# A change to a kernel

A Trainium2 kernel in Tile for eight cores. Each change is traced through the code before it is run; then its result is given, and at the end why.

## The reference

~~~python
import jax, jax.numpy as jnp
from jax import lax
import numpy as np
D_MODEL = 2048
BATCH = 1
SEQ = 512
DEPTH = 1
CHUNK = 64
D_MIX = D_MODEL
D_CONV = D_MIX // 2
CONV_GROUPS = 8
CONV_WIDTH = 3
D_GLA_V = D_MIX - D_CONV
GLA_HEADS = 4
GLA_DV = D_GLA_V // GLA_HEADS
GLA_DK = GLA_DV // 2
D_GLA_K = GLA_HEADS * GLA_DK
GATE_RANK = 16
GATE_NORMALIZER = 16.0
D_FF = 4 * D_MODEL
EPS = 1e-6
IN_SIZES = (D_CONV, D_CONV, D_CONV, D_GLA_K, D_GLA_K, D_GLA_V, D_GLA_V, GATE_RANK)
D_IN = sum(IN_SIZES)
kernel_name = "hymba_conv_gla_sqrelu_block"
def rmsnorm(x, g):
    xf = x.astype(jnp.float32)
    y = xf * lax.rsqrt(jnp.mean(xf * xf, axis=-1, keepdims=True) + EPS)
    return (y * g.astype(jnp.float32)).astype(x.dtype)
def group_rms(x, groups):
    xf = x.astype(jnp.float32).reshape(x.shape[:-1] + (groups, x.shape[-1] // groups))
    xf = xf * lax.rsqrt(jnp.mean(xf * xf, axis=-1, keepdims=True) + EPS)
    return xf.reshape(x.shape)
def short_conv_mixer(b_gate, c_gate, h, conv_w, conv_g):
    seq = h.shape[1]
    u = c_gate * h
    up = jnp.pad(u, ((0, 0), (CONV_WIDTH - 1, 0), (0, 0)))
    conv = sum(up[:, k:k + seq, :] * conv_w[:, k] for k in range(CONV_WIDTH))
    y = b_gate * conv
    return (group_rms(y, CONV_GROUPS) * conv_g.astype(jnp.float32)).astype(h.dtype)
def gla_chunk_causal(q, k, v, log_a):
    bsz, seq, nh, dk = q.shape
    dv = v.shape[-1]
    nc = seq // CHUNK
    f32 = jnp.float32
    q = q.astype(f32).reshape(bsz, nc, CHUNK, nh, dk) * (dk ** -0.5)
    k = k.astype(f32).reshape(bsz, nc, CHUNK, nh, dk)
    v = v.astype(f32).reshape(bsz, nc, CHUNK, nh, dv)
    la = log_a.astype(f32).reshape(bsz, nc, CHUNK, nh, dk)
    b_cum = jnp.cumsum(la, axis=2)
    b_end = b_cum[:, :, -1:]
    k_dec = k * jnp.exp(b_end - b_cum)
    kv = jnp.einsum('bnshk,bnshv->bnhkv', k_dec, v)
    decay = jnp.exp(b_end[:, :, 0])
    def step(state, xs):
        q_c, dec_c, kv_c = xs
        state = dec_c[..., None] * state + kv_c
        o_c = jnp.einsum('bthk,bhkv->bthv', q_c, state)
        return state, o_c
    s0 = jnp.zeros((bsz, nh, dk, dv), f32)
    xs = (jnp.moveaxis(q, 1, 0), jnp.moveaxis(decay, 1, 0), jnp.moveaxis(kv, 1, 0))
    _, o = lax.scan(step, s0, xs)
    return jnp.moveaxis(o, 0, 1).reshape(bsz, seq, nh, dv)
def setup_float32(seed: int = 0) -> dict:
    key = jax.random.key(0)
    ks = jax.random.split(key, 14)
    f32 = jnp.float32
    nrm = lambda k, shape, s: jax.random.normal(k, shape, f32) * s
    gain = lambda k, shape: 1.0 + 0.02 * jax.random.normal(k, shape, f32)
    return {
        "x": jax.random.normal(ks[0], (BATCH, SEQ, D_MODEL), f32),
        "norm1_g": gain(ks[1], (DEPTH, D_MODEL)),
        "w_in": nrm(ks[2], (DEPTH, D_MODEL, D_IN), D_MODEL ** -0.5),
        "w_gate_up": nrm(ks[3], (DEPTH, GATE_RANK, D_GLA_K), GATE_RANK ** -0.5),
        "b_gate": nrm(ks[4], (DEPTH, D_GLA_K), 0.1),
        "conv_w": nrm(ks[5], (DEPTH, D_CONV, CONV_WIDTH), CONV_WIDTH ** -0.5),
        "conv_norm_g": gain(ks[6], (DEPTH, D_CONV)),
        "gla_norm_g": gain(ks[7], (DEPTH, GLA_DV)),
        "w_out": nrm(ks[8], (DEPTH, D_MIX, D_MODEL), D_MIX ** -0.5),
        "norm2_g": gain(ks[9], (DEPTH, D_MODEL)),
        "w_ff1": nrm(ks[10], (DEPTH, D_MODEL, D_FF), D_MODEL ** -0.5),
        "w_ff2": nrm(ks[11], (DEPTH, D_FF, D_MODEL), D_FF ** -0.5),
        "norm_f_g": gain(ks[12], (D_MODEL,)),
    }
def reference_float32(x, norm1_g, w_in, w_gate_up, b_gate, conv_w, conv_norm_g, gla_norm_g,
              w_out, norm2_g, w_ff1, w_ff2, norm_f_g):
    bsz, seq, _ = x.shape
    split_at = [int(i) for i in np.cumsum(IN_SIZES)[:-1]]
    for l in range(DEPTH):
        u = rmsnorm(x, norm1_g[l])
        z = u @ w_in[l]
        cb, cc, ch, q, k, v, og, a_low = jnp.split(z, split_at, axis=-1)
        y_conv = short_conv_mixer(cb, cc, ch, conv_w[l], conv_norm_g[l])
        log_a = jax.nn.log_sigmoid(a_low @ w_gate_up[l] + b_gate[l]) / GATE_NORMALIZER
        o = gla_chunk_causal(q.reshape(bsz, seq, GLA_HEADS, GLA_DK),
                             k.reshape(bsz, seq, GLA_HEADS, GLA_DK),
                             v.reshape(bsz, seq, GLA_HEADS, GLA_DV),
                             log_a.reshape(bsz, seq, GLA_HEADS, GLA_DK))
        o = o * lax.rsqrt(jnp.mean(o * o, axis=-1, keepdims=True) + EPS)
        o = o * gla_norm_g[l].astype(jnp.float32) * jax.nn.silu(
            og.astype(jnp.float32).reshape(bsz, seq, GLA_HEADS, GLA_DV))
        y_gla = o.reshape(bsz, seq, D_GLA_V).astype(x.dtype)
        y = jnp.concatenate([y_conv, y_gla], axis=-1)
        x = x + y @ w_out[l]
        h = rmsnorm(x, norm2_g[l])
        x = x + jnp.square(jax.nn.relu(h @ w_ff1[l])) @ w_ff2[l]
    return rmsnorm(x, norm_f_g)
_drawn_inputs = setup_float32
def setup_float32(seed=0):
    import zlib
    import numpy as np
    out = dict(_drawn_inputs(seed))
    spreads = {}
    factors = {'b_gate': 3.608,
     'conv_norm_g': 4.672,
     'gla_norm_g': 7.89,
     'norm2_g': 3.511,
     'norm_f_g': 2.913}
    for name, (base, spread) in spreads.items():
        noise = np.random.default_rng([zlib.crc32(name.encode()), seed]).standard_normal(out[name].shape)
        drawn = base * np.exp(spread * noise) if base else spread * noise
        out[name] = __import__('jax').numpy.asarray(drawn.astype(out[name].dtype))
    for name, factor in factors.items():
        out[name] = (out[name] * factor).astype(out[name].dtype)
    return out
def setup_inputs():
    return {k: jnp.asarray(v).astype(jnp.bfloat16) for k, v in setup_float32(0).items()}
def reference(**inputs):
    out = reference_float32(**{k: v.astype(jnp.float32) for k, v in inputs.items()})
    return jax.tree.map(lambda v: v.astype(jnp.bfloat16), out)
~~~

## The kernel

This version passes the check below. Parts that the changes do not touch are left out, as marked.

~~~python
# ... lines 1 to 10 stand in the diff
def input_shard_spec():
    return {
        "w_gate_up": (None, None, C4),
        "b_gate": (None, C4),
# ... lines 15 to 22 left out
def kernel(tc, ins, outs):
# ... lines 24 to 27 left out
    w_in = ins["w_in"][0].rearrange("(k p) n -> p k n", p=128)
    with tc.sbuf_pool(name="sb", bufs=1) as sb, tc.sbuf_pool(name="wk", bufs=2) as wk, tc.tile_pool(
        name="ps", bufs=1, space=bass.MemoryType.PSUM
    ) as pp:
        def bank(tag, bufs, dt=F32, n=512):
            return pp.tile([128, n], dt, name=tag, tag=tag, bufs=bufs)
        nc.scalar.preload_act_table_set("natural_log_exp_and_others")
        def share(tag, shape, name, dt=BF):
            return sb.tile(shape, dt, name=name, tag=tag)
        xs2 = share("x_0", [128, 2, 2048], "x0")
        xs = [xs2[:, i, :] for i in range(2)]
        x_b = sb.tile([128, 512], BF, name="x_b")
        w_qk = share("w2_0", [128, 2, 16, 128], "w_qk")
        w_v = share("w2_1", [128, 16, 256], "w_v")
        w_og = share("w2_2", [128, 16, 256], "w_og")
        w_a = sb.tile([128, 16, 32], BF, name="w_a")
        vec1 = sb.tile([16, 128], BF, name="vec1")
# ... lines 45 to 59 stand in the diff
        wz = sb.tile([128, 256], BF, name="wz")
        nc.vector.memset(wz[:], 0.0)
        nc.vector.memset(identz[:], 0.0)
        def fill_where_zero(t, pattern, base, cm, fill, n):
            g.affine_select(
                out=t, in_=t, pattern=pattern, base=base, channel_multiplier=cm, compare_op=OP.not_equal, fill=fill
            )
        fill_where_zero(ident[:], [[-1, 128]], 0, 1, 1.0, 128)
        col16 = sb.tile([128, 1], F32, name="col16")
# ... lines 69 to 71 left out
        def ldx(i, eng):
            for c in range(2):
                eng.dma_start(
                    out=xs[i][:, c * 1024 : c * 1024 + 1024], in_=x[i * 128 : (i + 1) * 128, c * 1024 : c * 1024 + 1024]
                )
        ldx(1, nc.scalar)
        nc.vector.memset(wg[:], 0.0)
        nc.vector.memset(w_a[:], 0.0)
        with tc.manual_schedule(engines={mybir.EngineType.SP}):
# ... lines 81 to 102 stand in the diff
        def ldb(out, in_):
            d = nc.sync.dma_start(out=out, in_=in_)
            if len(bulk) >= 3:
                after(d, bulk[-3])
            bulk.append(d)
# ... lines 108 to 126 left out
        def load_w2(f, gate=None):
            w2[f] = share(f"w2_{f}", [128, 2, 8, 256], f"w2_{f}")
            for j in range(2):
                for r in (0, 4):
                    d = ldb(w2[f][:, j, r : r + 4], w2_v[f, j, :, r : r + 4])
                    if gate and j + r == 0:
# ... lines 133 to 145 stand in the diff
        nc.vector.memset(ones_f[:], 1.0)
        nc.vector.memset(tri[:], 1.0 / 16)
        g.affine_select(
            out=tri[:], in_=tri[:], pattern=[[-1, 128]], base=0, channel_multiplier=1, compare_op=OP.is_gt, fill=0.0
        )
        g.memset(tri[64:128, 0:64], 0.0)
        nc.vector.memset(blk[:], 0.0)
# ... lines 153 to 160 stand in the diff
                out=bsum[:],
                in_=bsum[:],
                pattern=[[4 * sgn, 32], [0, 4]],
                base=base,
# ... lines 165 to 168 left out
        for j in range(1, 4):
            nc.gpsimd.tensor_copy(out=wg[32 * j : 32 * j + 16, :], in_=wg[0:16, :])
        cols = sb.tile([128, 22], F32, name="cols")
        cw = sb.tile([128, 2, 3], F32, name="cw")
        wps = bank("sm", 4)
# ... lines 174 to 186 stand in the diff
                replica_groups=groups, shared_outs=[dst], sems=1, stream=f"s{next(seq)}"
            ) as cc:
                (recv,) = cc.sems
                inc = cc.remote_dma_broadcast_einops(dst, src, remote_sem=recv, repeat=pattern)
                cc.wait_inc(recv, inc, acquire=[dst])
# ... lines 192 to 196 left out
        def half_b0():
            junk = wk.tile([128, 512], BF, name="junkb", tag="sq")
            ss = wk.tile([128, 1], F32, name="ssq")
            nc.scalar.activation(junk[:], x_b[:], ACT.Square, accum_out=ss[:])
            return ss
        def half_b1(ss):
# ... lines 203 to 248 stand in the diff
            for t in range(2):
                nc.tensor.matmul(ps[:, t * 128 : t * 128 + 128], ones_f[:], dgs[t][:], start=True, stop=True)
            nc.scalar.copy(Rb[:], ps)
        def tr_mm(i, tag):
            pss = []
# ... lines 254 to 262 left out
        def tr_ev(i, pss, kq, act=False):
# ... lines 264 to 278 left out
        def colblock(h, w, mid=None, at=8):
            ps = bank("mm", 4)[:, 0:256]
            for k in range(16):
                if k == at and mid:
# ... lines 283 to 293 stand in the diff
            return pss
        def evac(h, dst, ps, act):
            if h == 0:
                nc.vector.tensor_tensor(out=dst, in0=ps, in1=Rb[:], op=OP.mult)
            elif act:
                nc.scalar.copy(dst, ps)
            else:
                nc.vector.tensor_copy(out=dst, in_=ps)
        def t256(name):
            return wk.tile([128, 256], F32, name=name, tag="t256", bufs=12)
        def t512(name):
            return wk.tile([128, 2, 256], F32, name=name, tag="t512", bufs=2)
        def two(ap):
            return ap.rearrange("p (m t) -> p m t", m=2)
        wv2 = [w_v[:, :, 0:128], w_v[:, :, 128:256]]
        wo2 = [w_og[:, :, 0:128], w_og[:, :, 128:256]]
        qk_s = [sb.tile([128, 2, 256], BF, name=f"qk_s{h}") for h in range(2)]
        v_s = [sb.tile([128, 2, 256], BF, name=f"v_s{h}") for h in range(2)]
        ys = [sb.tile([128, 2, 512], BF, name=f"ys{h}") for h in range(2)]
        S = share("S_X1", [128, 8, 256], "S", F32)
        Sb = {}
        hi_v = pid_v // 4
        def do_v(h, m, mid=None, at=8):
            ps = colblock(h, wv2[m], mid, at)
            evac(h, v_s[h][:, m, :], ps, True)
        def do_qk(h, m, mid=None):
            ps = colblock(h, w_qk[:, m], mid)
# ... lines 321 to 326 stand in the diff
                    mm_u(
# ... lines 328 to 347 stand in the diff
            nc.scalar.activation(tmp[:], tmp[:], ACT.Ln, bias=1.0)
            st[h].update(la=la, G=G, tmp=tmp)
        def gla_la(h):
            la, G, tmp = (st[h][n] for n in ("la", "G", "tmp"))
            nc.vector.scalar_tensor_tensor(out=la[:], in0=G, scalar=0.0, in1=tmp[:], op0=OP.min, op1=OP.subtract)
        def gla_t(h):
            tp = bank("sm", 4, BF, 1024)
            for t in range(2):
                sl = slice(t * 128, t * 128 + 128)
                nc.tensor.transpose(tp[:, 384 * t : 384 * t + 128], qk_s[h][:, 1, sl], ident)
                for m in range(2):
                    nc.tensor.transpose(
                        tp[:, 384 * t + 128 * (m + 1) : 384 * t + 128 * (m + 2)], v_s[h][:, m, sl], ident
                    )
            tp3 = tp[:, 0:768].rearrange("p (t c) -> p t c", t=2)
            vt = wk.tile([128, 2, 256], BF, name="vt")
            nc.scalar.copy(vt[:], tp3[:, :, 128:384])
            st[h].update(vt=vt, tp3=tp3)
        def gla_d(h):
            la, tp3 = st[h]["la"], st[h]["tp3"]
            D = bank("sm", 4)
            nc.tensor.matmul(D[:, 0:256], tri[:], la[:], start=True, stop=True)
            for t in range(2):
                nc.tensor.matmul(
                    D[:, 256 + 2 * t : 258 + 2 * t], la[:, t * 128 : t * 128 + 128], blk[:], start=True, stop=True
                )
            ex = wk.tile([128, 260], F32, name="ex")
            nc.scalar.activation(ex[:], D[:, 0:260], ACT.Exp)
            kd = wk.tile([128, 2, 128], BF, name="kd")
            nc.vector.tensor_tensor(
                out=kd[:], in0=tp3[:, :, 0:128], in1=ex[:, 0:256].rearrange("p (t c) -> p t c", t=2), op=OP.mult
# ... lines 379 to 385 stand in the diff
                nc.tensor.matmul(
                    kvp[c % 2][:, c // 2 * 256 : c // 2 * 256 + 256],
                    kd[r0 : r0 + 64, c // 2, :],
                    vt[r0 : r0 + 64, c // 2, :],
# ... lines 390 to 395 stand in the diff
                src = kvp[c % 2][:, c // 2 * 256 : c // 2 * 256 + 256]
                if n == 0:
                    nc.vector.tensor_copy(out=S[:, 0, :], in_=src)
                else:
                    nc.vector.scalar_tensor_tensor(
# ... lines 401 to 403 left out
                        in1=src,
                        op0=OP.mult,
                        op1=OP.add,
                    )
                if c % 2:
# ... lines 409 to 422 stand in the diff
                    eng.tensor_tensor(
                        out=dst[:],
                        in0=U[:, m, o + j : o + j + 256],
                        in1=cw[:, m, j : j + 1].broadcast_to([128, 256]),
                        op=OP.mult,
# ... lines 428 to 443 left out
        def gla_o(h):
            op = bank("sm", 4)
            for c in range(4):
                for m in range(2):
                    nc.tensor.matmul(
                        op[:, m * 256 + c * 64 : m * 256 + c * 64 + 64],
                        st[h]["Sb"][:, c, m * 128 : m * 128 + 128],
                        qk_s[h][:, 0, c * 64 : c * 64 + 64],
                        start=True,
                        stop=True,
                    )
            sq = wk.tile([128, 2, 256], BF, name="osq", tag="sq")
            nc.scalar.activation(sq[:], two(op[:]), ACT.Square)
            st[h].update(op=op, osq=sq)
        def gla_n(h):
# ... lines 459 to 468 stand in the diff
                    in0=op[:, m * 256 : m * 256 + 256],
                    scalar=cols[:, 20 + m : 21 + m],
                    in1=ro[:],
                    op0=OP.mult,
                    op1=OP.mult,
                )
# ... lines 475 to 517 stand in the diff
        x1g = [sb.tile([128, 2, 256], BF, name=f"x1g{h}") for h in range(2)]
        x1r = [sb.tile([128, 2, 256], BF, name=f"x1r{h}") for h in range(2)]
        ss1 = [sb.tile([128, 2], F32, name=f"ss1_{h}") for h in range(2)]
# ... lines 521 to 554 stand in the diff
            xall[h] = share(f"gat{2 - 2 * h}", [128, 8, 2, 256], f"xall{h}")
            allgather(xall[h][:], x1g[h][:], "R p c f -> S p R c f")
        def resid(h):
            tp = bank("sm", 4, BF, 1024)
# ... lines 559 to 563 left out
            X = X1[:, 2 * h : 2 * h + 2, :]
            nc.vector.tensor_copy(out=X, in_=tp[:, 0:512].rearrange("p (t c) -> p t c", t=2))
            for t in range(2):
                junk = wk.tile([128, 256], BF, name="junk2", tag="csq")
                nc.scalar.activation(junk[:], X[:, t, :], ACT.Square, accum_out=ss1[h][:, t : t + 1])
            allgather(ss8[h][:], ss1[h][:], "R p c -> S p R c")
        def resid_b(h):
# ... lines 571 to 573 left out
            nc.vector.tensor_scalar(
                out=r2[h][:], in0=r2[h][:], scalar1=1.0 / 2048, scalar2=EPS, op0=OP.mult, op1=OP.add
            )
            nc.vector.reciprocal(out=r2[h][:], in_=r2[h][:])
# ... lines 578 to 589 stand in the diff
                        w1[fp][:, k, j * 128 : j * 128 + 128],
                        xall[h][:, k // 2, k % 2, :],
                        start=k == 0,
                        stop=k == 15,
                    )
# ... lines 595 to 601 stand in the diff
        ftags = ["gat1", "gat2", "gat0", "gat1"]
        def p4(i, cs=slice(0, 256)):
            h, t = i // 2, i % 2
            ps = bank("mm", 4)[:, cs]
            for fp in range(4):
                for j in range(2):
                    for r in range(8):
                        nc.tensor.matmul(
                            ps,
                            aall[h][fp][:, r, j, t * 128 : t * 128 + 128],
                            w2[fp][:, j, r, cs],
                            start=fp + j + r == 0,
# ... lines 614 to 710 stand in the diff
            gla_la(1)
# ... lines 712 to 727 stand in the diff
            p3(0, 1)
            p2(1)
            e2(1)
            p3(0, 2)
# ... lines 732 to 735 left out
            p3(1, 1)
            p3(1, 2)
            p3(1, 3)
            resid_b(1)
            fa = {}
# ... lines 741 to 756 stand in the diff
~~~

## The check

Each version is built for the chip and then run in the instruction-level simulator with its race detector on. The run must end, and the outputs must be finite and agree with the reference within bounds. A version can fail by a data race, a semaphore race, a deadlock, NaN or inf, wrong values, a read of memory that it has not written, or a refusal by the build. The simulator fills memory that was never written with NaN and refuses most reads of bytes that still belong to an earlier tile. Tile gives a tile its slot at its first write; tiles of one tag take their slots in the order in which the code first writes them, while other ready work may be reordered; a deadlock over slots is found when the kernel is built.

## Change 1, to the kernel above

~~~diff
--- before.py
+++ after.py
@@ -1,10 +1,10 @@
-import math
 from concourse import mybir
 import concourse.bass as bass
 C8 = ("core_a", "core_b", "hbm")
 C4 = ("core_b", "hbm")
 BF = mybir.dt.bfloat16
 F32 = mybir.dt.float32
+U16 = mybir.dt.uint16
 ACT = mybir.ActivationFunctionType
 OP = mybir.AluOpType
 EPS = 1e-6
@@ -45,15 +45,14 @@
         vec = sb.tile([6, 128], BF, name="vec")
         cw_b = sb.tile([128, 2, 3], BF, name="cw_b")
         wg = sb.tile([128, 128], BF, name="wg")
-        bg = sb.tile([1, 128], BF, name="bg")
         gf_b = sb.tile([128, 256], BF, name="gf_b")
         x_own = sb.tile([128, 4, 256], BF, name="x_own")
         w_o = share("w_o", [128, 16, 256], "w_o")
         w1 = [share(f"w1_{i}", [128, 16, 256], f"w1_{i}") for i in range(4)]
         w2 = {}
-        def ldw(dst, off, n):
-            for s in (0, 8):
-                nc.sync.dma_start(out=dst[:, s : s + 8, :], in_=w_in[:, s : s + 8, bass.ds(off, n)])
+        def ldw(dst, off, n, step=8):
+            for s in range(0, 16, step):
+                nc.sync.dma_start(out=dst[:, s : s + step, :], in_=w_in[:, s : s + step, bass.ds(off, n)])
         g = nc.gpsimd
         identz = sb.tile([128, 384], BF, name="identz")
         ident = identz[:, 128:256]
@@ -81,22 +80,21 @@
             ldx(0, nc.sync)
             pid = nc.sync.partition_id()
             hi = pid // 4
-            ldw(w_v, 4096 - hi * 3072 + (pid % 4) * 256, 256)
-            nc.sync.dma_start(out=w_a[:, :, 0:16], in_=w_in[:, :, 6144:6160])
-            ldw(w_qk[:, 1], 3584 - hi * 1408 + (pid % 4) * (hi * 128 + 128), 128)
-            nc.sync.dma_start(out=wg[0:16, :], in_=ins["w_gate_up"][0])
-            nc.sync.dma_start(out=bg[:], in_=ins["b_gate"][:, :])
-            nc.sync.dma_start(out=wg[16:17, :], in_=ins["b_gate"][:, :])
+            ldw(w_v, 4096 - hi * 3072 + (pid % 4) * 256, 256, 4)
             nc.sync.dma_start(
                 out=x_b[:], in_=x[bass.ds(pid * 32 + 256, 32), :].rearrange("t (j c) -> (t j) c", j=4)
             )
+            ldw(w_qk[:, 1], 3584 - hi * 1408 + (pid % 4) * (hi * 128 + 128), 128)
+            nc.sync.dma_start(out=w_a[:, :, 0:16], in_=w_in[:, :, 6144:6160])
+            nc.sync.dma_start(out=wg[0:16, :], in_=ins["w_gate_up"][0])
+            nc.sync.dma_start(out=wg[16:17, :], in_=ins["b_gate"][:, :])
+            ldw(w_og, 5120 - hi * 5120 + (pid % 4) * 256, 256)
         pid_v = nc.vector.partition_id()
         ldw(w_qk[:, 0], 3072 - hi * 1024 + (pid % 4) * (hi * 128 + 128), 128)
         nc.sync.dma_start(out=vec[0:2, :], in_=ins["norm2_g"][0].rearrange("(k p) -> k p", p=128))
         nc.sync.dma_start(out=vec[2:4, :], in_=ins["conv_norm_g"][0].rearrange("(k p) -> k p", p=128))
         nc.sync.dma_start(out=vec[4:6, :], in_=ins["gla_norm_g"][0].rearrange("(k p) -> k p", p=128))
         nc.sync.dma_start(out=cw_b[:], in_=ins["conv_w"][0].rearrange("(m p) k -> p m k", p=128))
-        ldw(w_og, 5120 - hi * 5120 + (pid % 4) * 256, 256)
         nc.sync.dma_start(out=gf_b[:], in_=ins["norm_f_g"][:].unsqueeze(0).broadcast_to([128, 256]))
         wo_v = ins["w_out"][0].rearrange("(k p) n -> p k n", p=128)
         bulk = []
@@ -133,13 +131,13 @@
                         after(d, gate)
         load_w2(3)
         ones_m = sb.tile([128, 128], BF, name="ones_m")
-        tri = sb.tile([128, 128], F32, name="tri")
-        blk = sb.tile([128, 2], F32, name="blk")
+        tri = sb.tile([128, 128], BF, name="tri")
+        blk = sb.tile([128, 2], BF, name="blk")
         bsum = sb.tile([128, 128], F32, name="bsum")
         epst = sb.tile([128, 1], F32, name="epst")
         U = sb.tile([128, 2, 514], F32, name="U")
-        lns = sb.tile([128, 1], F32, name="lns")
-        ones_b = sb.tile([1, 128], BF, name="ones_b")
+        ones_h = sb.tile([128, 128], BF, name="ones_h")
+        eps2 = sb.tile([128, 1], F32, name="eps2")
         nc.vector.memset(epst[:], EPS)
         nc.vector.memset(ones_m[:], 1.0 / 128)
         ones_f = sb.tile([128, 128], BF, name="ones_f")
@@ -153,8 +151,8 @@
         nc.vector.memset(blk[0:64, 0:1], 1.0 / 16)
         nc.vector.memset(blk[64:128, 1:2], 1.0 / 16)
         nc.vector.memset(U[:, :, 0:2], 0.0)
-        nc.vector.memset(lns[:], -0.5 * math.log(128.0))
-        nc.vector.memset(ones_b[:], 1.0)
+        nc.vector.memset(ones_h[:], 1.0 / 256)
+        nc.vector.memset(eps2[:], 128 * EPS)
         nc.vector.memset(bsum[:], 1.0 / 2048)
         for sgn, base in ((-1, 0), (1, 3)):
             g.affine_select(
@@ -174,13 +172,12 @@
         for _ in range(11):
             nc.tensor.matmul(wps[:, 0:256], wz[:, 0:128], wz[:], start=True, stop=True)
         g1c = cols[:, 0:16]
-        def rs(dst, src, scale, bias=0.0):
-            n = src.shape[0]
-            nc.scalar.activation(dst, src, ACT.Ln, bias=epst[0:n, :], scale=scale)
-            nc.scalar.activation(dst, dst, ACT.Exp, scale=-0.5, bias=bias)
+        def rs(dst, src, eps=epst, scale=1.0):
+            nc.scalar.activation(dst, src, ACT.Ln, bias=eps[:], scale=scale)
+            nc.scalar.activation(dst, dst, ACT.Exp, scale=-0.5)
         uT0 = share("uT_0", [128, 16, 256], "uT0")
-        uT1 = share("uT_1", [128, 8, 16, 32], "uT1")
-        u_b = sb.tile([128, 16, 32], BF, name="u_b")
+        uT1 = share("uT_1", [128, 8, 17, 32], "uT1")
+        u_b = sb.tile([128, 17, 32], BF, name="u_b")
         seq = iter(range(100))
         def allgather(dst, src, pattern):
             with tc.collective(
@@ -203,46 +200,56 @@
             q = bank("sm", 4)[:, 0:1]
             nc.tensor.matmul(q, bsum[:], ss[:], start=True, stop=True)
             r = wk.tile([128, 1], F32, name="rstd")
-            rs(r[:], q, 1.0)
-            dg = wk.tile([128, 128], BF, name="diag", bufs=4)
-            nc.scalar.activation(dg[:], ident[:], ACT.Identity, scale=r[:])
-            return dg
+            rs(r[:], q)
+            return diag(r)
         def half_b2(dg):
             ps = bank("sm", 4)
             for c in range(4):
                 nc.tensor.matmul(
                     ps[:, c * 128 : c * 128 + 128], x_b[:, c * 128 : c * 128 + 128], dg[:], start=True, stop=True
                 )
+            return ps
+        def half_b3(ps):
             nc.vector.tensor_tensor(
-                out=u_b[:].rearrange("p (j c) t -> p c j t", j=4),
+                out=u_b[:, 0:16, :].rearrange("p (j c) t -> p c j t", j=4),
                 in0=ps[:].rearrange("p (c t j) -> p c j t", c=4, j=4),
                 in1=g1c.rearrange("p (j c) -> p c j", j=4).unsqueeze(3).broadcast_to([128, 4, 4, 32]),
                 op=OP.mult,
             )
+        def half_b4():
+            aps = bank("sm", 4)[:, 0:32]
+            for k in range(4):
+                for j in range(4):
+                    nc.tensor.matmul(
+                        aps[32 * j : 32 * j + 32, :],
+                        w_a[:, 4 * j + k, :],
+                        u_b[:, 4 * j + k, :],
+                        start=k == 0,
+                        stop=k == 3,
+                    )
+            return aps
+        def half_b5(aps):
+            nc.vector.tensor_scalar(out=u_b[:, 16, :], in0=aps, scalar1=col16[:], scalar2=None, op0=OP.add)
             allgather(
                 uT1[:].rearrange("p r k t -> p r (k t)"), u_b[:].rearrange("p k t -> p (k t)"), "R p c -> S p R c"
             )
-        def stats_sq(i, n):
+        def sq_act(x, acc):
             junk = wk.tile([128, 2048], BF, name="junk", tag="junk", bufs=2)
-            ss = wk.tile([128, 2], F32, name="ss")
-            nc.scalar.activation(junk[:, 0:n], xs[i][:, 0:n], ACT.Square, accum_out=ss[:, 0:1])
+            nc.scalar.activation(junk[:, 0 : x.shape[1]], x, ACT.Square, accum_out=acc)
+        def sq_dve(x, acc):
+            junk = wk.tile([128, 2048], BF, name="junkv", tag="junk", bufs=2)
             nc.vector.scalar_tensor_tensor(
-                out=junk[:, n:],
-                in0=xs[i][:, n:],
-                scalar=1.0,
-                in1=xs[i][:, n:],
-                op0=OP.mult,
-                op1=OP.mult,
-                accum_out=ss[:, 1:2],
-            )
-            return ss
+                out=junk[:, 0 : x.shape[1]], in0=x, scalar=1.0, in1=x, op0=OP.mult, op1=OP.mult, accum_out=acc
+            )
+        def diag(r):
+            dg = wk.tile([128, 128], BF, name="diag", bufs=4)
+            nc.vector.tensor_scalar(out=dg[:], in0=ident, scalar1=r[:], scalar2=None, op0=OP.mult)
+            return dg
         def stats_r(ss):
             r = wk.tile([128, 1], F32, name="rstd")
-            nc.vector.tensor_reduce(out=r[:], in_=ss[:], axis=mybir.AxisListType.X, op=OP.add)
-            rs(r[:], r[:], 1.0 / 2048)
-            dg = wk.tile([128, 128], BF, name="diag", bufs=4)
-            nc.scalar.activation(dg[:], ident[:], ACT.Identity, scale=r[:])
-            return dg
+            nc.vector.tensor_tensor(out=r[:], in0=ss[:, 0:1], in1=ss[:, 1:2], op=OP.add)
+            rs(r[:], r[:], scale=1.0 / 2048)
+            return diag(r)
         Rb = sb.tile([128, 256], F32, name="Rb")
         def row_rb(dgs):
             ps = bank("sm", 4)[:, 0:256]
@@ -283,11 +290,11 @@
                     mid()
                 mm_u(ps, w[:, k, :], h, k, start=k == 0, stop=k == 15)
             return ps
-        def colblock2(h, ws, mids={}):
+        def colblock2(h, ws, mids={}, step=8):
             pss = [bank("mm", 4)[:, 0:256] for _ in ws]
-            for k0 in (0, 8):
+            for k0 in range(0, 16, step):
                 for i, w in enumerate(ws):
-                    for k in range(k0, k0 + 8):
+                    for k in range(k0, k0 + step):
                         if (k0, i, k - k0) in mids:
                             mids[(k0, i, k - k0)]()
                         mm_u(pss[i], w[:, k, :], h, k, start=k == 0, stop=k == 15)
@@ -321,6 +328,11 @@
             evac(h, qk_s[h][:, m, :], ps, m == 0)
         st = [{}, {}]
         def gla_a(h):
+            if h:
+                aT = wk.tile([128, 256], BF, name="aT")
+                nc.gpsimd.tensor_copy(out=aT[:].rearrange("p (r t) -> p r t", r=8), in_=uT1[:, :, 16, :])
+                st[h]["aT"] = [aT[:, t * 128 : t * 128 + 128] for t in range(2)]
+                return
             aps = bank("sm", 4)[:, 0:256]
             for j in range(4):
                 for k in range(4):
@@ -328,20 +340,15 @@
                         aps[32 * j : 32 * j + 32, :], w_a[:, 4 * j + k, :], h, 4 * j + k, start=k == 0, stop=k == 3
                     )
             aT = wk.tile([128, 256], BF, name="aT")
-            if h == 0:
-                evac(h, aT[:], aps, False)
-            else:
-                nc.vector.tensor_scalar(out=aT[:], in0=aps, scalar1=col16[:], scalar2=None, op0=OP.add)
-            st[h]["aT"] = aT
+            evac(h, aT[:], aps, False)
+            nc.vector.tensor_scalar(out=aT[:], in0=aT[:], scalar1=col16[:], scalar2=None, op0=OP.add)
+            st[h]["aT"] = [aT[:, t * 128 : t * 128 + 128] for t in range(2)]
         def gla_g(h):
             aT = st[h]["aT"]
             G = bank("sm", 4)[:, 0:256]
             for t in range(2):
-                gt = G[:, t * 128 : t * 128 + 128]
-                nc.tensor.matmul(gt, aT[:, t * 128 : t * 128 + 128], wg[:], start=True, stop=h == 1)
-                if h == 0:
-                    nc.tensor.matmul(gt, ones_b[:], bg[:], start=False, stop=True)
-            la = t256("la")
+                nc.tensor.matmul(G[:, t * 128 : t * 128 + 128], aT[t], wg[:], start=True, stop=True)
+            la = wk.tile([128, 256], BF, name="la")
             tmp = t256("tmp")
             nc.scalar.activation(tmp[:], G, ACT.Abs)
             nc.scalar.activation(tmp[:], tmp[:], ACT.Exp, scale=-1.0)
@@ -379,7 +386,7 @@
             )
             st[h].update(ex=ex, kd=kd)
         def gla_s(h):
-            kd, vt, ex = st[h]["kd"], st[h]["vt"], st[h]["ex"]
+            kd, vt = st[h]["kd"], st[h]["vt"]
             kvp = [bank("sm", 4), bank("sm", 4)]
             for c in range(4):
                 r0 = c % 2 * 64
@@ -390,6 +397,9 @@
                     start=True,
                     stop=True,
                 )
+            st[h]["kvp"] = kvp
+        def gla_s2(h):
+            ex, kvp = st[h]["ex"], st[h]["kvp"]
             Sb = wk.tile([128, 4, 256], BF, name=f"Sb{h}", tag="Sb")
             for c in range(4):
                 n = 4 * h + c
@@ -409,14 +419,15 @@
                     nc.scalar.copy(Sb[:, c - 1 : c + 1, :], S[:, n - 1 : n + 1, :])
             st[h]["Sb"] = Sb
         def do_conv(h, m):
-            eng = nc.vector if m else nc.gpsimd
+            pool = m == 1 - h
+            eng = nc.gpsimd if pool else nc.vector
             if h == 0 and m == 1:
                 nc.gpsimd.tensor_copy(out=cw[:], in_=cw_b[:])
             o = 256 * h
             eng.tensor_tensor(out=U[:, m, 2 + o : 258 + o], in0=qk_s[h][:, m, :], in1=v_s[h][:, m, :], op=OP.mult)
             cv = t256(f"cv{h}{m}")
             st[h][f"cv{m}"] = cv
-            if m == 0:
+            if pool:
                 tap = t256("tap")
                 for j in (2, 1, 0):
                     dst = cv if j == 2 else tap
@@ -459,10 +470,10 @@
             op, sq = st[h]["op"], st[h]["osq"]
             sp = bank("sm", 4)[:, 0:256]
             for m in range(2):
-                nc.tensor.matmul(sp, ones_m[:], sq[:, m, :], start=m == 0, stop=m == 1)
+                nc.tensor.matmul(sp, ones_h[:], sq[:, m, :], start=m == 0, stop=m == 1)
             ro = t256("ro")
-            rs(ro[:], sp, 0.5 / 128.0, bias=lns[:])
-            for m in range(2):
+            rs(ro[:], sp, eps2)
+            for m in (1, 0) if h == 0 else (0, 1):
                 oR = t256(f"oR{h}{m}")
                 nc.vector.scalar_tensor_tensor(
                     out=oR[:],
@@ -475,43 +486,41 @@
                 st[h][f"oR{m}"] = oR
         def og_mm(h, m, mid=None, at=8):
             st[h][f"ogps{m}"] = colblock(h, wo2[m], mid, at)
-        def og_p(h, m):
+        def og_e(h, m):
             ps = st[h][f"ogps{m}"]
             if h == 0:
                 og = wk.tile([128, 256], F32, name="ogs", bufs=2)
                 evac(h, og[:], ps, False)
                 ps = og[:]
-            cv = st[h][f"cv{m}"]
             m_ = t256("og_m")
             nc.vector.tensor_scalar(out=m_[:], in0=ps, scalar1=-80.0, scalar2=None, op0=OP.max)
+            nc.scalar.activation(m_[:], m_[:], ACT.Exp, scale=-1.0)
+            st[h][f"og{m}"] = ps, m_
+        def og_c(h, m):
+            ps, cv = st[h][f"og{m}"][0], st[h][f"cv{m}"]
             nc.vector.tensor_tensor(out=cv[:], in0=cv[:], in1=ps, op=OP.mult)
             sq = wk.tile([128, 256], BF, name="csq", tag="csq")
             nc.scalar.activation(sq[:], cv[:], ACT.Square)
-            nc.scalar.activation(m_[:], m_[:], ACT.Exp, scale=-1.0)
-            st[h][f"og{m}"] = ps, m_, sq
-        def og_ms(h, m):
-            ps, m_, sq = st[h][f"og{m}"]
-            cv, oR = st[h][f"cv{m}"], st[h][f"oR{m}"]
+            st[h][f"csq{m}"] = sq
+        def slot(h, m, i):
+            return ys[h][:, bass.ds(i, 1), m * 256 : m * 256 + 256].rearrange("p o t -> p (o t)")
+        def ms_c(h, m):
+            cv = st[h][f"cv{m}"]
             ms = bank("sm", 4)[:, 0:256]
-            nc.tensor.matmul(ms, ones_m[:], sq[:], start=True, stop=True)
+            nc.tensor.matmul(ms, ones_m[:], st[h][f"csq{m}"][:], start=True, stop=True)
             rc = t256("rc")
-            rs(rc[:], ms, 1.0)
-            nc.scalar.activation(m_[:], m_[:], ACT.Ln, bias=1.0)
-            nc.scalar.activation(m_[:], m_[:], ACT.Exp, scale=-1.0)
-            nc.vector.tensor_tensor(out=oR[:], in0=oR[:], in1=ps, op=OP.mult)
+            rs(rc[:], ms)
             nc.vector.scalar_tensor_tensor(
-                out=ys[h][:, bass.ds(1 - hi_v, 1), m * 256 : m * 256 + 256].rearrange("p o t -> p (o t)"),
-                in0=cv[:],
-                scalar=cols[:, 18 + m : 19 + m],
-                in1=rc[:],
-                op0=OP.mult,
-                op1=OP.mult,
-            )
+                out=slot(h, m, 1 - hi_v), in0=cv[:], scalar=cols[:, 18 + m : 19 + m], in1=rc[:], op0=OP.mult, op1=OP.mult
+            )
+        def ms_s(h, m):
+            ps, m_ = st[h][f"og{m}"]
+            nc.vector.tensor_scalar(out=m_[:], in0=m_[:], scalar1=1.0, scalar2=None, op0=OP.add)
+            nc.vector.reciprocal(out=m_[:], in_=m_[:])
+            nc.vector.tensor_tensor(out=m_[:], in0=ps, in1=m_[:], op=OP.mult)
+        def ms_g(h, m):
             nc.vector.tensor_tensor(
-                out=ys[h][:, bass.ds(hi_v, 1), m * 256 : m * 256 + 256].rearrange("p o t -> p (o t)"),
-                in0=oR[:],
-                in1=m_[:],
-                op=OP.mult,
+                out=slot(h, m, hi_v), in0=st[h][f"oR{m}"][:], in1=st[h][f"og{m}"][1][:], op=OP.mult
             )
         yall = {}
         xall = {}
@@ -521,34 +530,36 @@
         ss8 = [sb.tile([128, 8, 2], F32, name=f"ss8_{h}") for h in range(2)]
         r2 = [sb.tile([128, 2], F32, name=f"r2_{h}") for h in range(2)]
         X1 = share("S_X1", [128, 4, 256], "X1", F32)
-        def e1(h):
-            yall[h] = share(f"gat{h}", [128, 8, 2, 256], f"yall{h}")
-            allgather(yall[h][:].rearrange("p r c f -> p r (c f)"), ys[h][:, 0, :], "R p f -> S p R f")
-        def p2(h, mid=None):
-            pms = []
-            for m in range(2):
-                if m and mid:
-                    mid()
-                pm = bank("mm", 4)[:, 0:256]
-                pms.append(pm)
-                for c in range(2):
+        def e1(h, m):
+            if h not in yall:
+                yall[h] = share(f"gat{h}", [128, 2, 8, 256], f"yall{h}")
+            allgather(yall[h][:, m], ys[h][:, 0, m * 256 : m * 256 + 256], "R p f -> S p R f")
+        def p2(h, mids={}, cs=(0, 1)):
+            pms = [bank("mm", 4)[:, 0:256] for _ in range(2)]
+            for i, c in enumerate(cs):
+                for m in range(2):
+                    pm = pms[m]
+                    if (i, m) in mids:
+                        mids[i, m]()
                     for r in range(8):
                         nc.tensor.matmul(
                             pm,
                             w_o[:, (r + 4) % 8 * 2 + c, m * 128 : m * 128 + 128],
-                            yall[h][:, r, c, :],
-                            start=c + r == 0,
-                            stop=False,
+                            yall[h][:, c, r, :],
+                            start=i + r == 0,
+                            stop=i == 1 and r == 7,
                         )
-                for t in range(2):
-                    nc.tensor.matmul(
-                        pm,
-                        x_own[:, 2 * h + t, m * 128 : m * 128 + 128],
-                        identz[:, 128 - 128 * t : 384 - 128 * t],
-                        start=False,
-                        stop=t == 1,
-                    )
-                nc.scalar.activation(x1g[h][:, m, :], pm, ACT.Identity, scale=cols[:, 16 + m : 17 + m])
+                        if i == 0 and r == 0:
+                            for t in range(2):
+                                nc.tensor.matmul(
+                                    pm[:, t * 128 : t * 128 + 128],
+                                    x_own[:, 2 * h + t, m * 128 : m * 128 + 128],
+                                    ident,
+                                    start=False,
+                                    stop=False,
+                                )
+                    if i == 1:
+                        nc.scalar.activation(x1g[h][:, m, :], pm, ACT.Identity, scale=cols[:, 16 + m : 17 + m])
             for m in range(2):
                 nc.vector.tensor_copy(out=x1r[h][:, m, :], in_=pms[m])
         def e2(h):
@@ -578,12 +589,12 @@
         aT2 = [sb.tile([128, 8, 256], BF, name=f"aT2_{h}") for h in range(2)]
         aall = [[], []]
         atags = [["uT_0", "uT_1", "x_0", "w_o"], ["w1_0", "w1_1", "w1_2", "w1_3"]]
-        def p3(h, fp, mid=None):
+        def p3(h, fp, mid=None, at=(1, 0)):
             ps = bank("mm", 4)
             for j in range(2):
                 f = 2 * fp + j
                 for k in range(16):
-                    if mid and j == 1 and k == 0:
+                    if mid and (j, k) == at:
                         mid()
                     nc.tensor.matmul(
                         ps[:, j * 256 : j * 256 + 256],
@@ -595,7 +606,11 @@
             rl = t512("rl")
             nc.scalar.activation(rl[:], two(ps[:]), ACT.Relu)
             e = nc.vector.tensor_tensor(out=aT2[h][:, 2 * fp : 2 * fp + 2, :], in0=rl[:], in1=rl[:], op=OP.mult)
-            al = share(atags[h][fp], [128, 8, 2, 256], f"aall{h}{fp}")
+            if atags[h][fp] == "uT_1":
+                al = share("uT_1", [128, 8 * 17 * 32], f"aall{h}{fp}")[:, 0:4096]
+                al = al.rearrange("p (r j t) -> p r j t", r=8, j=2)
+            else:
+                al = share(atags[h][fp], [128, 8, 2, 256], f"aall{h}{fp}")
             aall[h].append(al)
             allgather(al[:], aT2[h][:, 2 * fp : 2 * fp + 2, :], "R p c f -> S p R c f")
             return e
@@ -614,97 +629,104 @@
                             stop=fp == 3 and j == 1 and r == 7,
                         )
             return ps
-        def p4_x2(i, ps, cs=slice(0, 256)):
+        def p4_x2(i, ps, cs=slice(0, 256), fall=None):
             h, t = i // 2, i % 2
             n = cs.stop - cs.start
             x2 = t256("x2")[:, cs]
             nc.vector.scalar_tensor_tensor(
                 out=x2, in0=ps, scalar=r2[h][:, t : t + 1], in1=X1[:, i, cs], op0=OP.mult, op1=OP.add
             )
-            ss = wk.tile([128, 1], F32, name="ss2")
-            fin = wk.tile([128, n + 2], BF, name="fin", tag=f"fin{n}", bufs=2)
+            fin = wk.tile([128, n + 2], U16, name="fin", tag=f"fin{n}", bufs=2)
             junk = wk.tile([128, 256], BF, name="junk2", tag="csq")[:, cs]
-            nc.scalar.activation(junk, x2, ACT.Square, accum_out=ss[:])
-            nc.vector.tensor_tensor(out=fin[:, 0:n], in0=x2, in1=gf_b[:, cs], op=OP.mult)
-            nc.vector.tensor_copy(out=fin[:, n : n + 1], in_=ss[:])
-            nc.vector.tensor_tensor(out=fin[:, n + 1 : n + 2], in0=ss[:], in1=fin[:, n : n + 1], op=OP.subtract)
-            fall = share(ftags[i] if cs.start == 0 else "gat2", [128, 8, n + 2], f"fall{i}{cs.start}")
-            allgather(fall[:], fin[:], "R p c -> S p R c")
-            return fall
-        def p4_tot(fall):
-            n = fall.shape[2] - 2
+            nc.scalar.activation(
+                junk, x2, ACT.Square, scale=2048.0**-0.5, accum_out=fin[:, n : n + 2].bitcast(F32)
+            )
+            nc.vector.tensor_tensor(out=fin[:, 0:n].bitcast(BF), in0=x2, in1=gf_b[:, cs], op=OP.mult)
+            allgather(fall, fin[:], "R p c -> S p R c")
+        def p4_out(i, fall):
+            n = fall.shape[3] - 2
             tot = wk.tile([128, 1], F32, name="tot")
+            rf = wk.tile([128, 1], F32, name="rf")
             nc.vector.tensor_reduce(
-                out=tot[:], in_=fall[:, :, n : n + 2], axis=mybir.AxisListType.XY, op=OP.add
-            )
-            return tot
-        def p4_out(i, falls, bias):
-            rf = wk.tile([128, 1], F32, name="rf")
-            nc.scalar.activation(rf[:], p4_tot(falls[-1])[:], ACT.Ln, bias=bias, scale=1.0 / 2048)
-            nc.scalar.activation(rf[:], rf[:], ACT.Exp, scale=-0.5)
+                out=tot[:], in_=fall[:, :, :, n : n + 2].bitcast(F32), axis=mybir.AxisListType.XYZ, op=OP.add
+            )
+            rs(rf[:], tot[:])
             fo = wk.tile([128, 8, 256], BF, name="fo", tag="junk", bufs=2)
-            parts = []
-            c0 = 0
-            for f in falls:
-                n = f.shape[2] - 2
-                parts.append((f, n, c0))
-                c0 += n
-            for f, n, c in parts:
-                nc.scalar.activation(fo[:, 6:8, c : c + n], f[:, 6:8, 0:n], ACT.Identity, scale=rf[:])
-            for a, b in ((0, 4), (4, 6)):
-                for f, n, c in parts:
-                    nc.vector.tensor_scalar(
-                        out=fo[:, a:b, c : c + n], in0=f[:, a:b, 0:n], scalar1=rf[:], scalar2=None, op0=OP.mult
-                    )
-            for c in range(2):
+            def io(a):
+                o = fo[:, a : a + 2, :].rearrange("p r (h c) -> p r h c", c=n)
+                return o, fall[:, :, a : a + 2, 0:n].bitcast(BF).rearrange("p h r c -> p r h c")
+            def store(a):
                 nc.sync.dma_start(
-                    out=out[0, i * 128 : i * 128 + 128, c * 1024 : c * 1024 + 1024],
-                    in_=fo[:, 4 * c : 4 * c + 4, :].rearrange("p r c -> p (r c)"),
+                    out=out[0, i * 128 : i * 128 + 128, a * 256 : a * 256 + 512],
+                    in_=fo[:, a : a + 2, :].rearrange("p r c -> p (r c)"),
                 )
+            o, f = io(4)
+            nc.scalar.activation(o, f, ACT.Identity, scale=rf[:])
+            for a in (0, 2, 6):
+                o, f = io(a)
+                nc.vector.tensor_scalar(out=o, in0=f, scalar1=rf[:], scalar2=None, op0=OP.mult)
+            for a in (0, 2, 4, 6):
+                store(a)
         order = {mybir.EngineType.PE, mybir.EngineType.Activation, mybir.EngineType.DVE}
         with tc.manual_schedule(engines=order):
             vps = bank("sm", 4, BF, 1024)
             nc.tensor.transpose(vps[:, 0:16], vec1[:], ident[0:16, 0:16])
             nc.vector.tensor_copy(out=cols[:, 0:16], in_=vps[:, 0:16])
+            ss = [wk.tile([128, 2], F32, name="ss") for _ in range(2)]
+            sq_act(xs[0][:, 0:1024], ss[0][:, 0:1])
             t0 = tr_mm(0, "mm")
             t1 = tr_mm(1, "sm")
             tr_ev(0, t0, 0)
             tr_ev(0, t0, 1, True)
             tr_ev(0, t0, 2)
             tr_ev(0, t0, 3)
-            q0 = stats_sq(0, 1536)
             tr_ev(1, t1, 1, True)
             tr_ev(1, t1, 0)
             tr_ev(1, t1, 2)
             tr_ev(1, t1, 3, True)
-            d0 = stats_r(q0)
-            q1 = stats_sq(1, 512)
-            dgs = [d0, stats_r(q1)]
-            pss = colblock2(0, wv2)
+            sq_dve(xs[0][:, 1024:], ss[0][:, 1:2])
+            sq_act(xs[1][:, 0:1280], ss[1][:, 0:1])
+            sq_dve(xs[1][:, 1280:], ss[1][:, 1:2])
+            dgs = [stats_r(ss[0]), stats_r(ss[1])]
+            pss = colblock2(0, wv2, step=4)
+            ssb = half_b0()
             row_rb(dgs)
+            dgb = half_b1(ssb)
+            bps = []
+            ps1 = colblock(0, w_qk[:, 1], lambda: bps.append(half_b2(dgb)))
             for m in range(2):
                 evac(0, v_s[0][:, m, :], pss[m], False)
-            ssb = half_b0()
+            half_b3(bps[0])
+            aps = half_b4()
+            evac(0, qk_s[0][:, 1, :], ps1, False)
+            half_b5(aps)
+            do_conv(0, 1)
             gla_a(0)
-            do_qk(0, 1, lambda: gla_g(0))
-            gla_la(0)
-            do_conv(0, 1)
-            dgb = half_b1(ssb)
-            do_qk(0, 0, lambda: (gla_t(0), gla_d(0)))
-            do_conv(0, 0)
-            half_b2(dgb)
+            gla_t(0)
             vps = bank("sm", 4, BF, 1024)
             nc.tensor.transpose(vps[:, 0:6], vec[:], ident[0:6, 0:6])
             nc.vector.tensor_copy(out=cols[:, 16:22], in_=vps[:, 0:6])
-            pss = colblock2(0, [wo2[1], wo2[0]], {(0, 1, 0): lambda: gla_s(0), (8, 1, 4): lambda: gla_o(0)})
+            gla_g(0)
+            gla_la(0)
+            pss = colblock2(0, [wo2[1], wo2[0]], {(8, 0, 0): lambda: gla_d(0), (8, 1, 0): lambda: gla_s(0)})
             st[0].update(ogps1=pss[0], ogps0=pss[1])
-            og_p(0, 1)
-            og_p(0, 0)
-            do_v(1, 0, lambda: (gla_n(0), og_ms(0, 1)), 6)
+            og_e(0, 1)
+            og_c(0, 1)
+            gla_s2(0)
+            og_e(0, 0)
+            ms_s(0, 1)
+            do_qk(0, 0, lambda: ms_c(0, 1))
+            ms_s(0, 0)
+            do_conv(0, 0)
+            og_c(0, 0)
+            do_v(1, 0, lambda: gla_o(0), 8)
+            do_v(1, 1, lambda: (gla_n(0), ms_c(0, 0)), 6)
             gla_a(1)
-            do_v(1, 1, lambda: og_ms(0, 0), 2)
+            ms_g(0, 1)
+            ms_g(0, 0)
         with tc.manual_schedule(engines={mybir.EngineType.PE}):
-            e1(0)
+            e1(0, 1)
+            e1(0, 0)
             do_qk(1, 1)
             gla_g(1)
             do_conv(1, 1)
@@ -712,16 +734,23 @@
             do_qk(1, 0, lambda: gla_t(1))
             do_conv(1, 0)
             gla_d(1)
-            p2(0, lambda: gla_s(1))
+            p2(0, {(1, 0): lambda: (gla_s(1), gla_s2(1))}, (1, 0))
             e2(0)
             og_mm(1, 0, lambda: gla_o(1))
-            og_p(1, 0)
+            og_e(1, 0)
+            og_c(1, 0)
             gla_n(1)
+            ms_s(1, 0)
+            ms_g(1, 0)
             og_mm(1, 1)
-            og_ms(1, 0)
-            og_p(1, 1)
-            gate = p3(0, 0, lambda: og_ms(1, 1))
-            e1(1)
+            ms_c(1, 0)
+            e1(1, 0)
+            og_e(1, 1)
+            og_c(1, 1)
+            ms_s(1, 1)
+            ms_g(1, 1)
+            gate = p3(0, 0, lambda: ms_c(1, 1), (1, 4))
+            e1(1, 1)
             resid(0)
             load_w2(0, gate)
             load_w2(1)
@@ -741,16 +770,14 @@
             for i in range(3):
                 ps = p4(i)
                 if i:
-                    p4_out(i - 1, [fa[i - 1]], epst[:])
-                fa[i] = p4_x2(i, ps)
+                    p4_out(i - 1, fa[i - 1][:])
+                fa[i] = share(ftags[i], [128, 1, 8, 258], f"fall{i}", U16)
+                p4_x2(i, ps, fall=fa[i][:, 0])
             lo, hi_ = slice(0, 128), slice(128, 256)
+            fa[3] = share(ftags[3], [128, 2, 8, 130], "fall3", U16)
             ps = p4(3, lo)
-            p4_out(2, [fa[2]], epst[:])
-            f0 = p4_x2(3, ps, lo)
+            p4_out(2, fa[2][:])
+            p4_x2(3, ps, lo, fa[3][:, 0])
             ps = p4(3, hi_)
-            b = wk.tile([128, 1], F32, name="tot_b")
-            nc.vector.tensor_scalar(
-                out=b[:], in0=p4_tot(f0)[:], scalar1=1.0 / 2048, scalar2=EPS, op0=OP.mult, op1=OP.add
-            )
-            f1 = p4_x2(3, ps, hi_)
-            p4_out(3, [f0, f1], b[:])
+            p4_x2(3, ps, hi_, fa[3][:, 1])
+            p4_out(3, fa[3][:])
~~~

### Trace

1. Inventory, in diff order.
   - Imports: `math` goes, `U16` comes.
   - `bg`, `lns` and `ones_b` go. `ldw` gets `step`. SP loads are reordered, with `w_og` moved earlier.
   - `tri`, `blk` and `la` become BF. `ones_h` and `eps2` are added.
   - `rs` takes `eps`, `scale`.
   - `uT1` and `u_b` get a 17th row.
   - `half_b2` splits into b2 to b5.
   - Square statistics are split between ACT and DVE; `diag` runs on DVE.
   - `gla_a(1)` copies row 16 on Pool. `gla_s` is split. `do_conv` swaps engines.
   - `og_p`/`og_ms` become `og_e`, `og_c`, `ms_c`, `ms_s`, `ms_g`.
   - `e1` sends per m, with `yall` as [128,2,8,256]. `p2` is reordered.
   - Tag `uT_1` is reused by a flat tile.
   - The final stage packs an F32 sum into a U16 tile, and `fa[3]` holds two halves.

2. Gate for h=1. Does the shared row equal what each core computed before? `u_b` holds all 16 k-blocks for the core's 32 tokens. `half_b4` writes `aps[32*j : 32*j + 32, :]` for j=0..3, k=0..3, so all 128 partitions and all 16 blocks are covered. Each j has its own quadrant and opens with `start=k == 0`. `half_b5` adds `col16` and fills `u_b[:, 16, :]` before the gather, whose row is 17*32=544 on both sides. `gla_a(1)` reads `uT1[:, :, 16, :]` as (r t), token 32r+t. The loaded `w_a` columns 6144:6160 do not depend on pid, so the result fits every core. The Pool copy is SBUF to SBUF, which matters because the Trainium skill's PSUM page bars GpSimd from PSUM.

3. Gate for h=0. `bg` is gone; who adds the bias? `wg[16:17, :]` holds b_gate and `aT` now gets `+ col16` after the Rb multiply. The filling of `col16` is only partly printed, but the old h=1 path used `aT + col16` with `wg` and no `bg`, so row 16 carries the one. The bias enters unscaled by Rb, as it should.

4. BF `la`. `tri` and `blk` hold 1/16, exact in BF, and both matmul operands are now BF. Rounding `la` costs about 2^-9 per term, divided by 16 and summed over at most 64 tokens: a small exponent error. Values stay close.

5. GLA norm algebra. Old: scale 0.5/128 on a 1/128 sum, bias -0.5 ln 128, giving 128^-0.5 · rsqrt(mean/128+eps) = rsqrt(mean+128 eps). New: `ones_h` 1/256 and `eps2` = 128·EPS. Identical. `epst`, the default of `rs`, exists before its definition; every source now has 128 partitions.

6. SiLU. `m_ = exp(-max(og,-80))`, at most 5.5e34. `ms_s` adds 1, takes the reciprocal and multiplies by `ps`: finite. For h=1 `ps` lies in PSUM while `m_` and `cv` are in SBUF, so each DVE instruction has one PSUM input.

7. Order of named state. `og_c(0,1)` needs `cv1`: `do_conv(0, 1)` comes before it. `do_conv(0, 0)` on DVE reads `cw`, which Pool fills in the earlier (0,1) call. `ms_g(0, m)` needs `oR`: `gla_n(0)` runs inside `do_v(1, 1)` before it. `gla_o(0)` needs `Sb` and q: `gla_s2(0)` and `do_qk(0, 0)` precede. `e1(1, 0)` follows both `ms_c(1, 0)` and `ms_g(1, 0)`; `e1(1, 1)` follows the `p3` mid. Each read has its writer.

8. PSUM slots. Could "sm" (4) or "mm" (4) close a cycle? In the first block: `tp` lives until `kd`, `vps` is copied at once, `G` ends at `gla_la(0)`, and `D` takes the fourth slot. The two `kvp` take the freed `vps` and `G` slots and live until `gla_s2(0)`; meanwhile `ms_c(0,1)` needs one, free after `tp`/`D`. Later `op`, `sp`, `ms` make three. "mm" holds two `ogps` plus the `do_qk` bank. At h=1, `p2(0)` takes two, while `ogps0` ends at `ms_s(1, 0)` and `ogps1` at `ms_s(1, 1)`. Every last accessor precedes the write that needs its slot, so program order itself is a valid schedule.

9. Slots of `t256` (12). First block: cv01, tap, tmp, m_, m_, rc, cv00, ro, oR, oR, rc make 11; the next tmp is the twelfth. The 13th, cv11, needs a slot that has come free; cv01's has its last read in `ms_c(0,1)`. The 16th, an `m_`, follows `ms_g(0, 1)`. "diag" has three of four; "csq" and "ss" hold two at most.

10. `p2`. For m=0, i=0, r=0 `start` writes all 256 columns; then x_own matmuls accumulate into each half: `ident` at `pm[:, t*128...]` equals the old shifted `identz`. Groups m=0 and m=1 stand in separate banks, so one group's start cannot clear the other's bits. `yall[h][:, c, r, :]` matches the send of columns c*256. With `(1, 0)` the c=1 half, sent first, is used first.

11. `uT_1` reuse: 8*17*32=4352 elements, of which `[:, 0:4096]` becomes 8x2x256. Its first write, in `p3(0, 1)`, follows `og_mm(1, 1)`, the last `mm_u` on uT1.

12. Two collectives into one tile. Does the second gather touch bytes the first still owns? `yall[h][:, 0]` and `[:, 1]` are disjoint, as are `fa[3][:, 0]` and `[:, 1]`; each has its own `wait_inc` with `acquire=[dst]`. The builder's handling of a sliced shared output is not printed.

13. Final stage. `fin[:, n:n+2].bitcast(F32)` starts at byte 512 or 256, 4-byte aligned. In `fall` the strides are 516 or 260 bytes, whole F32 words, so the view is legal. Squares scaled by 2048^-0.5 sum to the mean over eight cores and, for `fa[3]`, both halves. `io` orders column h*128+c under r. Stores at a=0,2,4,6 cover 2048 columns. `fa[3]` takes gat1 after `p4_out(0)` has read `fa[0]`.

14. Space: la adds 1024 bytes, uT_1 512, ones_h 256, u_b 64; tri, bg and ones_b give back 768. Growth is about 1 KiB, and no total can be formed.

15. Weighing: no step leaves a fault. The riskiest access is the gather into slices of one tile; disjoint halves and `acquire=[dst]` on each close it. Next is the F32 view in `fin`, closed by its alignment. The forecast is a pass.

Verdict before the run: it passes the check (chance of passing: 83 in 100).

### Result

The version passed the check.

## Why change 1 passed

A near version produced NaN or inf:

~~~text
concourse.bass_interp.WorkerFailure: Worker process crashed during simulation: 3 (exit code 1), 5 (exit code 1)
Worker 3 raised bass_rust.NonfiniteError: fin_1413 has 1 nan elements, 0.0030281007751937986%
(The other workers' errors are in this exception's `raised`, and on stderr.)
~~~

From that version to this one:

~~~diff
--- before.py
+++ after.py
@@ -5,4 +5,5 @@
 BF = mybir.dt.bfloat16
 F32 = mybir.dt.float32
+U16 = mybir.dt.uint16
 ACT = mybir.ActivationFunctionType
 OP = mybir.AluOpType
@@ -636,10 +637,10 @@
                 out=x2, in0=ps, scalar=r2[h][:, t : t + 1], in1=X1[:, i, cs], op0=OP.mult, op1=OP.add
             )
-            fin = wk.tile([128, n + 2], BF, name="fin", tag=f"fin{n}", bufs=2)
+            fin = wk.tile([128, n + 2], U16, name="fin", tag=f"fin{n}", bufs=2)
             junk = wk.tile([128, 256], BF, name="junk2", tag="csq")[:, cs]
             nc.scalar.activation(
                 junk, x2, ACT.Square, scale=2048.0**-0.5, accum_out=fin[:, n : n + 2].bitcast(F32)
             )
-            nc.vector.tensor_tensor(out=fin[:, 0:n], in0=x2, in1=gf_b[:, cs], op=OP.mult)
+            nc.vector.tensor_tensor(out=fin[:, 0:n].bitcast(BF), in0=x2, in1=gf_b[:, cs], op=OP.mult)
             allgather(fall, fin[:], "R p c -> S p R c")
         def p4_out(i, fall):
@@ -654,5 +655,5 @@
             def io(a):
                 o = fo[:, a : a + 2, :].rearrange("p r (h c) -> p r h c", c=n)
-                return o, fall[:, :, a : a + 2, 0:n].rearrange("p h r c -> p r h c")
+                return o, fall[:, :, a : a + 2, 0:n].bitcast(BF).rearrange("p h r c -> p r h c")
             def store(a):
                 nc.sync.dma_start(
@@ -771,8 +772,8 @@
                 if i:
                     p4_out(i - 1, fa[i - 1][:])
-                fa[i] = share(ftags[i], [128, 1, 8, 258], f"fall{i}")
+                fa[i] = share(ftags[i], [128, 1, 8, 258], f"fall{i}", U16)
                 p4_x2(i, ps, fall=fa[i][:, 0])
             lo, hi_ = slice(0, 128), slice(128, 256)
-            fa[3] = share(ftags[3], [128, 2, 8, 130], "fall3")
+            fa[3] = share(ftags[3], [128, 2, 8, 130], "fall3", U16)
             ps = p4(3, lo)
             p4_out(2, fa[2][:])
~~~

The riskiest place is the final statistic. `accum_out=fin[:, n : n + 2].bitcast(F32)` puts a 4-byte sum into two 2-byte elements, where the earlier kernel wrote a rounded bf16 part and a bf16 remainder, both ordinary finite numbers.

The low half of an F32 word is only mantissa bits. Read as bf16, it is a NaN whenever its eight exponent bits are all ones and its seven mantissa bits are not all zero, although the F32 word is finite.

In the near version `fin` is a BF tile, and the message reports `fin_1413 has 1 nan elements, 0.0030281007751937986%`. One of 128 × 258 = 33024 elements is exactly that share, so `fin` with n = 256 is meant. The message gives no column, but the repair leaves every written bit as it was and its outputs are finite. So no data column and no F32 sum held a NaN, and the element is a sum's low half.

The deciding rule follows from the message and the repair together: the simulator tests `fin` for NaN in the dtype in which the send reads it, in the near version BF. `U16` on `fin` and on `fa` leaves no float pattern to test in the send; the columns go through `.bitcast(BF)` and the sum through `.bitcast(F32)`. Alignment holds too: byte 512 or 256, strides 516 and 260, all multiples of 4. Whether a chip would mind the BF typing is not run.

The trace in hindsight. Step 13 met the deciding access but tested only alignment and strides. It never asked why the tile is `U16`, so the NaN risk closed without a reason.

Step 8 is false in code order: "live until `gla_s2(0)`; meanwhile `ms_c(0,1)` needs one". `gla_s2(0)`, the last reader of `kvp`, stands before `ms_c(0, 1)`. Likewise "two `ogps` plus the `do_qk` bank": for h=0 `evac` in `og_e(0, 0)` reads the last of them before `do_qk(0, 0)`.

The other two counts hold on recount: 11 tiles before `tmp` of h=1 and 4352 elements.

Step 3 leaned on the partly printed filling of `col16`, step 12 on unprinted handling of sliced destinations; the run leaves neither failing.

To carry over. When a change packs an F32 word into a tile of a 2-byte type, check what the simulator sees in each half under the dtype in which each access reads it, as well as alignment; an integer tile sent as integers, with bitcast views for the rest, keeps raw halves out of the NaN check.
